# Transformer stack with two attentions, gated FFNs and convolution mixing blocks

A Trainium2 kernel in raw Bass, and a series of changes to it. Each change is traced through the code, then its result is given.

The kernel keeps the activations in SBUF as eight 128-row tiles of 512 columns and streams weight tiles through two slots, each split into a high and a low part so that the tensor engine sums three products per tile into `G[0]` or `G[1]`. The scalar engine forms the high parts, squares and activations. The vector engine does most of the emptying of `G` and forms low parts, residuals and convolution taps. The Pool engine adds squares into `ssum`, takes inverse roots, folds the modulation weights and does the remaining taps. Every engine runs its own program with `Fori` loops, and counted semaphores such as `used`, `evac`, `w_lo`, `x_lo` and `mix_lo` order one buffer's writers and readers.

## The inputs

The reference program's inputs, by name, type and shape:

~~~text
x: float32 [1, 512, 1024]
norm_mix: float32 [2, 1024]
w_qkv_a: float32 [1, 1024, 3072]
w_o_a: float32 [1, 1024, 1024]
norm_kv: float32 [1024]
w_kv: float32 [1024, 2048]
w_q_b: float32 [1, 1024, 1024]
w_o_b: float32 [1, 1024, 1024]
norm_ffn: float32 [2, 1024]
w_gate: float32 [2, 1024, 2816]
w_up: float32 [2, 1024, 2816]
w_down: float32 [2, 2816, 1024]
norm_final: float32 [1024]
c_2: float32 [1, 1024]
w_ada_2: float32 [1, 1024, 6144]
b_ada_2: float32 [1, 6144]
norm_mix_g_2: float32 [1, 1024]
w_in_2: float32 [1, 1024, 7168]
conv_short_w_2: float32 [1, 3, 1024]
w_short_out_2: float32 [1, 1024, 1024]
conv_conf_w_2: float32 [1, 31, 1024]
conv_conf_b_2: float32 [1, 1024]
conf_ln_g_2: float32 [1, 1024]
conf_ln_b_2: float32 [1, 1024]
w_conf_out_2: float32 [1, 1024, 1024]
w_o_2: float32 [1, 1024, 1024]
norm_ffn_g_2: float32 [1, 1024]
w_ffn_in_2: float32 [1, 1024, 5632]
w_ffn_out_2: float32 [1, 2816, 1024]
final_norm_g_2: float32 [1024]
~~~

## The kernel

This version passes the check below. Parts that the changes do not touch are left out, as marked.

~~~python
from contextlib import ExitStack
import numpy as np
import concourse.bass as bass
from concourse import mybir
F32 = mybir.dt.float32
F32R = mybir.dt.float32r
BF16 = mybir.dt.bfloat16
ALU = mybir.AluOpType
ACT = mybir.ActivationFunctionType
P = 128
SEQ = 512
D = 1024
KD = D // P
HEADS = 16
HD = 64
PAIRS = HEADS // 2
DFF = 2816
FT = DFF // P
PARTS = (8, 8, 6)
SHORT_K = 3
CONF_K = 31
EPS = 1e-6
LN_EPS = 1e-5
BLK = 128
NB = SEQ // BLK
NEG = -1e30
U_QKV = (0, 50)
U_WO = (12, 62)
U_FFN = (16, 66, 140)
U_CONF, U_SHORT, U_GA, U_GB, U_CO, U_OUT = 100, 108, 120, 128, 132, 136
U_END = U_FFN[2] + (2 * FT + len(PARTS) * KD) // 2
CHUNKS = ((0, 384), (384, 768), (768, 1280))
OFF_K = {3: 0, 2: 128, 1: 384, 0: 768}
OFF_Q = {0: 0, 1: 128, 2: 384, 3: 768}
TRI = 1280
C_ID, C_ONE, C_NTRI, C_NONE, C_MASK, C_PERM, C_COS, C_SIN, C_COUNT = 0, 128, 256, 384, 512, 640, 768, 1280, 1792
C_ALL = C_COUNT + TRI
V_MIX0, V_MIX1, V_KV, V_FFN0, V_FFN1, V_FIN, V_MIX2, V_CB, V_LG, V_LB, V_FFN2, V_FIN2, V_C, V_ADA = (
    0, 8, 16, 24, 32, 40, 48, 56, 64, 72, 80, 88, 96, 104)
V_SW = V_ADA + 48
V_CW = V_SW + KD * SHORT_K
V_ALL = V_CW + KD * CONF_K
M_SH1, M_SC1, M_G1, M_SH2, M_SC2, M_G2 = 0, 8, 16, 24, 32, 40
HALVES = ((range(0, 13), range(26, 28)), (range(13, 26), range(28, 31)))
ND = sum(len(a) for a, _ in HALVES)
NP_OPS = 2 * (CONF_K - ND) - 1
def constants():
# ... lines 48 to 63 left out
    t[:, C_COS:C_COS + SEQ] = np.tile(np.cos(angle), (4, 1))
    t[:, C_SIN:C_SIN + SEQ] = np.tile(np.sin(angle), (4, 1))
# ... lines 66 to 74 left out
def wait(eng, sem, value):
    if isinstance(value, int) and value <= 0:
        return
    eng.wait_ge(sem, value)
# ... lines 79 to 82 left out
def loop(eng, lo, hi, body, peel=False):
    if peel:
        body(lo)
        lo += 1
    with eng.Fori(lo, hi) as i:
        body(i)
def build_program(nc, x_t, const_d, vec_d, stream, ada_w, out_t):
    with ExitStack() as ctx:
        def sb(name, shape, dt=F32, stack=ctx):
            return stack.enter_context(nc.sbuf_tensor(name, shape, dt))
        def sem(name):
            return ctx.enter_context(nc.semaphore(name))
# ... lines 95 to 105 left out
        ssum = sb("ssum", [P, SEQ])
        sq = [sb(f"sq{s}", [P, SEQ]) for s in range(2)]
        tmp = [sb(f"tmp{s}", [P, SEQ]) for s in range(2)]
        modc = sb("modc", [P, 48])
        cs = sb("cs", [P, KD])
        small = sb("small", [P, 16])
        gmc = sb("gmc", [P, 16])
        mhalf = sb("mhalf", [P, 1])
        with ExitStack() as r:
            sph, spl, wa = sb("sph", [P, TRI], F32R, r), sb("spl", [P, TRI], F32R, r), sb("wa", [P, TRI], F32, r)
        with ExitStack() as r:
            ma, sgb = sb("ma", [P, KD, SEQ], F32, r), sb("sgb", [P, KD, SEQ], F32, r)
        x2h, x2l = sb("x2h", [P, KD, SEQ], F32R), sb("x2l", [P, KD, SEQ], F32R)
# ... lines 119 to 131 left out
        PADC = CONF_K - 1
        PADS = SHORT_K - 1
# ... lines 134 to 137 left out
        G = [ctx.enter_context(nc.psum_tensor(f"G{s}", [P, SEQ], F32)) for s in range(2)]
        Z = [ctx.enter_context(nc.psum_tensor(f"Z{s}", [P, SEQ], F32)) for s in range(3)]
        O = ctx.enter_context(nc.psum_tensor("O", [P, SEQ], F32))
        T = ctx.enter_context(nc.psum_tensor("T", [P, SEQ], F32))
        M = ctx.enter_context(nc.psum_tensor("M", [P, SEQ], F32))
# ... lines 143 to 146 left out
        evac = [sem("evac0"), sem("evac1")]
        consts = sem("consts")
        cs_ready = sem("cs_ready")
        ss_clear = sem("ss_clear")
        sq_ready, sq_added = sem("sq_ready"), sem("sq_added")
        stat = sem("stat")
        var_ready, rstd_ready = sem("var_ready"), sem("rstd_ready")
        mod_t = sem("mod_t")
        x_hi, x_lo = sem("x_hi"), sem("x_lo")
        x2_hi, x2_lo = sem("x2_hi"), sem("x2_lo")
        z_done, z_abs, z_exp, z_ln = sem("z_done"), sem("z_abs"), sem("z_exp"), sem("z_ln")
        sp_ready, sp_hi, sp_lo, cum = sem("sp_ready"), sem("sp_hi"), sem("sp_lo"), sem("cum")
        w_exp = sem("w_exp")
# ... lines 160 to 183 left out
        def f32(ap):
            return ap.bitcast(F32)
        def tile(buf, n):
            return buf[:, n, :] if isinstance(n, int) else buf[:, bass.ds(n, 1), :].rearrange("p a s -> p (a s)")
        def col(buf, n):
            return buf[:, n:n + 1] if isinstance(n, int) else buf[:, bass.ds(n, 1)]
# ... lines 190 to 266 left out
                    def step(j):
                        g = 3 * par + j
                        return U_QKV[layer] + 3 * i + g // 2, g % 2
# ... lines 270 to 307 left out
                    def values():
                        eng.wait_ge(v_tr, gp)
                        eng.activation(vn[1 - par][:, :, :].rearrange("p b d -> p (b d)"), T[:, :],
                                       ACT.Copy).then_inc(v_nat, 1)
# ... lines 312 to 358 left out
            def ffn(which, hid, last):
                u, f = U_FFN[which], FT * which
                for part, nt in enumerate(PARTS):
                    with eng.Fori(u, u + nt) as v:
                        n = v - u
                        split_hi(v + 1, 0)
                        if which < 2:
                            eng.wait_ge(evac[0], v + 1)
                            eng.activation(si[:, :], gs[:, :], ACT.Silu).then_inc(silu, 1)
                            split_hi(v + 1, 1)
                            wait_apart(eng, a_raw, n + f + 1, passed)
                            eng.activation(tile(hid, n), af[:, :], ACT.Copy).then_inc(a_hi, 1)
                        else:
                            eng.wait_ge(used, 2 * v + 1)
                            eng.wait_ge(evac[1], v)
                            eng.activation(sgt[:, :], G[0][:, :], ACT.Silu).then_inc(evac[0], 1)
                            split_hi(v + 1, 1)
                            wait_apart(eng, evac[1], v + 1, passed)
                            eng.activation(tile(hid, n), csb[:, :], ACT.Copy).then_inc(a_hi, 1)
                    u, f = u + nt, f + nt
                    if part < len(PARTS) - 1:
                        with eng.Fori(u, u + KD // 2) as v:
                            split_hi(v + 1, 0)
                            split_hi(v + 1, 1)
                    else:
                        last(u)
                    u += KD // 2
# ... lines 386 to 420 left out
                    def step(j):
                        g = 3 * par + j
                        return U_SHORT + 3 * i + g // 2, g % 2
# ... lines 424 to 463 left out
        def _(eng):
            def split_lo(u, s):
                if isinstance(u, int) and u >= U_END:
                    return
                eng.wait_ge(w_hi, 2 * u + s + 1)
                eng.tensor_tensor(wl[s][:, :, :], raw[s][:, :, :], f32(wh[s][:, :, :]), ALU.subtract).then_inc(w_lo, 1)
            def operand_lo(hi, lo, n, gain, hi_sem, lo_sem, count):
                eng.wait_ge(hi_sem, count + 1)
                eng.scalar_tensor_tensor(tile(lo, n), tile(h, n), gain, f32(tile(hi, n)), ALU.mult,
                                         ALU.subtract).then_inc(lo_sem, 1)
            def residual(u0, gate=None, x_before=None, x2_before=None, gains=None, gains2=None, last=False):
                def pair(u):
                    for s in range(2):
                        n = 2 * (u - u0) + s
                        eng.wait_ge(used, 2 * u + s + 1)
                        if gate is None:
                            eng.tensor_tensor(tile(h, n), G[s][:, :], tile(h, n), ALU.add).then_inc(evac[s], 1)
                        else:
                            eng.scalar_tensor_tensor(tile(h, n), G[s][:, :], col(modc, gate + n), tile(h, n),
                                                     ALU.mult, ALU.add).then_inc(evac[s], 1)
                        split_lo(u + 1, s)
                        if gains is not None:
# ... lines 486 to 488 left out
                            operand_lo(x2h, x2l, n, col(vec, gains2 + n), x2_hi, x2_lo, x2_before + n)
                with eng.Fori(u0, u0 + KD // 2 - last) as u:
                    pair(u)
                if last:
                    pair(u0 + KD // 2 - 1)
            def statistic(idx, eps):
                eng.wait_ge(stat, idx + 1)
                eng.tensor_scalar(tmp[0][:, :], O[:, :], 1.0 / D, eps, ALU.mult, ALU.add).then_inc(var_ready, 1)
            def attention(layer):
                base = PAIRS * layer
                def slot(i, par, gemm=True, attn=True):
                    p = 2 * i + par
                    a, gp = p - 1, p + base
                    def step(j):
                        g = 3 * par + j
                        return U_QKV[layer] + 3 * i + g // 2, g % 2
                    def project(j):
                        u, s = step(j)
                        eng.wait_ge(used, 2 * u + s + 1)
                        if j < 2:
                            wait(eng, qk_lo, 2 * gp)
                        else:
                            wait(eng, v_tr, gp)
                        if j == 0:
                            eng.scalar_tensor_tensor(qkv[j][:, :], G[s][:, :], HD ** -0.5, rstd[:, :], ALU.mult,
                                                     ALU.mult).then_inc(evac[s], 1)
                        else:
                            eng.tensor_tensor(qkv[j][:, :], G[s][:, :], rstd[:, :], ALU.mult).then_inc(evac[s], 1)
                        split_lo(u + 1, s)
                    def scores_a(hh):
# ... lines 519 to 588 left out
            def ffn(which, last):
                u, f = U_FFN[which], FT * which
                for part, nt in enumerate(PARTS):
                    def hidden(v):
                        n = v - u
                        if which < 2:
                            eng.wait_ge(used, 2 * v + 1)
                            wait(eng, silu, n + f)
                            eng.tensor_tensor(gs[:, :], G[0][:, :], rstd[:, :], ALU.mult).then_inc(evac[0], 1)
                            split_lo(v + 1, 0)
                            eng.wait_ge(used, 2 * v + 2)
                            wait(eng, a_raw, n + f)
                            eng.tensor_tensor(us[:, :], G[1][:, :], rstd[:, :], ALU.mult).then_inc(evac[1], 1)
                            split_lo(v + 1, 1)
                        else:
                            split_lo(v + 1, 0)
                            eng.wait_ge(used, 2 * v + 2)
                            eng.wait_ge(evac[0], v + 1)
                            eng.wait_ge(a_lo, n + f)
                            eng.tensor_tensor(csb[:, :], G[1][:, :], sgt[:, :], ALU.mult).then_inc(evac[1], 1)
                            split_lo(v + 1, 1)
                    loop(eng, u, u + nt, hidden, peel=which + part == 0)
                    u, f = u + nt, f + nt
                    if part < len(PARTS) - 1:
                        residual(u, gate=M_G2 if which == 2 else None)
                    else:
                        last(u)
                    u += KD // 2
            def modulated(gm, shift, hi, lo, before, x_before):
                with eng.Fori(0, KD // 2) as i:
                    for s in range(2):
                        n = 2 * i + s
                        eng.wait_ge(x_lo, n + x_before - 1)
                        eng.scalar_tensor_tensor(tmp[s][:, :], tile(h, n), col(gmc, gm + n), rstd[:, :], ALU.mult,
                                                 ALU.mult).then_inc(mod_t, 1)
                    for s in range(2):
                        n = 2 * i + s
                        eng.wait_ge(x_hi, n + x_before + 1)
                        eng.wait_ge(mod_t, n + before + 1)
                        eng.scalar_tensor_tensor(tile(lo, n), tmp[s][:, :], col(modc, shift + n), f32(tile(hi, n)),
                                                 ALU.add, ALU.subtract).then_inc(x_lo, 1)
            def taps(t, half, part, tile_i):
                ks = list(HALVES[half][0])
                cut = [0, 4, 8, len(ks)]
                for m in range(cut[part], cut[part + 1]):
# ... lines 634 to 637 left out
                    if k == 0:
                        eng.tensor_scalar(tile(acc, t), tile(src, t), weight, None, ALU.mult).then_inc(tap_d, 1)
                    else:
                        eng.wait_ge(tap_d, done_before)
                        eng.scalar_tensor_tensor(tile(acc, t), tile(src, t), weight, tile(acc, t), ALU.mult,
                                                 ALU.add).then_inc(tap_d, 1)
            def conv_end(t):
                eng.wait_ge(tap_p, NP_OPS * t + NP_OPS)
                eng.wait_ge(tap_d, ND * t + ND)
                eng.scalar_tensor_tensor(tile(acc, t), tile(acc, t), col(vec, V_CB + t), tmp[0][:, :], ALU.add,
                                         ALU.add).then_inc(u_ready, 1)
# ... lines 649 to 666 left out
            statistic(S_FFN1, EPS)
            eng.wait_ge(rstd_ready, 4)
            ffn(1, lambda u: residual(u))
            eng.wait_ge(ada_mm, 48)
            eng.tensor_tensor(modc[:, :], M[:, 0:48], vec[:, V_ADA:V_ADA + 48], ALU.add).then_inc(modc_ready, 1)
            eng.wait_ge(modc_ready, 1)
            for at, scale, gain in ((0, M_SC1, V_MIX2), (KD, M_SC2, V_FFN2)):
                eng.scalar_tensor_tensor(gmc[:, at:at + KD], modc[:, scale:scale + KD], 1.0, vec[:, gain:gain + KD],
                                         ALU.add, ALU.mult).then_inc(gmc_ready, 1)
            statistic(S_FIN, EPS)
            eng.wait_ge(rstd_ready, 5)
            for n in range(KD):
                eng.scalar_tensor_tensor(h[:, n, :], h[:, n, :], vec[:, V_FIN + n:V_FIN + n + 1], rstd[:, :],
                                         ALU.mult, ALU.mult).then_inc(y_ready, 1)
            statistic(S_MIX2, EPS)
            eng.wait_ge(rstd_ready, 6)
            eng.wait_ge(gmc_ready, 2)
            eng.wait_ge(y_ready, KD)
# ... lines 685 to 687 left out
                eng.wait_ge(evac[1], u + 1)
                eng.tensor_tensor(cin[:, bass.ds(u - U_CONF, 1), PADC:].rearrange("p a s -> p (a s)"), G[0][:, :],
                                  sgt[:, :], ALU.mult).then_inc(evac[0], 1)
                split_lo(u + 1, 0)
                split_lo(u + 1, 1)
            eng.wait_ge(evac[0], U_CONF + KD)
            def short(i):
                for par in range(2):
                    n = 2 * i + par
                    def step(j):
                        g = 3 * par + j
                        return U_SHORT + 3 * i + g // 2, g % 2
                    u, s = step(0)
                    split_lo(u + 1, s)
                    taps(i, par, 0, i)
                    uc, sc = u, s
                    u, s = step(1)
                    eng.wait_ge(evac[sc], uc + 1)
                    eng.wait_ge(used, 2 * u + s + 1)
                    wait(eng, s_lo, n)
                    eng.tensor_tensor(cv[:, PADS:], G[s][:, :], csb[:, :], ALU.mult).then_inc(evac[s], 1)
                    split_lo(u + 1, s)
                    uv, sv = u, s
                    taps(i, par, 1, i)
                    for k in range(SHORT_K):
                        weight = col(vec, SHORT_K * n + V_SW + k)
                        if k == 0:
                            eng.wait_ge(evac[sv], uv + 1)
                            eng.tensor_scalar(sq[1][:, :], cv[:, 0:SEQ], weight, None, ALU.mult).then_inc(s_tap, 1)
                        else:
                            eng.wait_ge(s_tap, SHORT_K * n + k)
                            eng.scalar_tensor_tensor(sq[1][:, :], cv[:, k:k + SEQ], weight, sq[1][:, :], ALU.mult,
                                                     ALU.add).then_inc(s_tap, 1)
                    u, s = step(2)
                    eng.wait_ge(s_tap, SHORT_K * n + SHORT_K)
                    eng.wait_ge(used, 2 * u + s + 1)
                    eng.tensor_tensor(sq[0][:, :], G[s][:, :], sq[1][:, :], ALU.mult).then_inc(evac[s], 1)
                    split_lo(u + 1, s)
                    taps(i, par, 2, i)
                    eng.wait_ge(s_hi, n + 1)
                    eng.wait_ge(evac[s], u + 1)
                    eng.tensor_tensor(tile(yl, n), sq[0][:, :], f32(tile(yh, n)), ALU.subtract).then_inc(s_lo, 1)
                conv_end(i)
            loop(eng, 0, KD // 2, short, peel=True)
            with eng.Fori(0, KD // 2) as i:
                for par in range(2):
                    u = U_GA + 2 * i + par
                    split_lo(u + 1, 0)
                    taps(i + KD // 2, par, 0, i + KD // 2)
                    taps(i + KD // 2, par, 1, i + KD // 2)
                    eng.wait_ge(used, 2 * u + 2)
                    eng.wait_ge(evac[0], u + 1)
                    eng.tensor_tensor(tile(ma, 2 * i + par), G[1][:, :], sgt[:, :], ALU.mult).then_inc(evac[1], 1)
                    split_lo(u + 1, 1)
                    taps(i + KD // 2, par, 2, i + KD // 2)
                conv_end(i + KD // 2)
            statistic(S_MEAN, 0.0)
            eng.wait_ge(var_ready, S_MEAN + 1)
            eng.wait_ge(u_ready, KD)
            with eng.Fori(U_GB, U_GB + KD // 2) as u:
                for s in range(2):
                    n = 2 * (u - U_GB) + s
                    eng.tensor_tensor(tile(acc, n), tile(acc, n), tmp[0][:, :], ALU.subtract).then_inc(centred, 1)
                    split_lo(u + 1, s)
            statistic(S_VAR, LN_EPS)
            eng.wait_ge(rstd_ready, 7)
            eng.wait_ge(centred, KD)
            def ln_lo(n):
                eng.wait_ge(u_hi, n + 1)
                eng.tensor_tensor(yl[:, n, :], acc[:, n, :], f32(yh[:, n, :]), ALU.subtract).then_inc(u_lo, 1)
            for n in range(KD):
                eng.tensor_tensor(acc[:, n, :], acc[:, n, :], rstd[:, :], ALU.mult).then_inc(ln_t, 1)
                if n >= 2:
                    ln_lo(n - 2)
            ln_lo(KD - 2)
            ln_lo(KD - 1)
            eng.wait_ge(evac[1], U_GB)
            def mix(u):
                for s in range(2):
                    n = 2 * (u - U_CO) + s
                    wait(eng, mix_lo, n - 1)
                    eng.wait_ge(used, 2 * u + s + 1)
                    eng.tensor_tensor(tmp[s][:, :], G[s][:, :], tile(sgb, n), ALU.mult).then_inc(evac[s], 1)
                    split_lo(u + 1, s)
                    eng.wait_ge(evac[s], u + 1)
                    eng.tensor_tensor(tmp[s][:, :], tmp[s][:, :], tile(ma, n), ALU.add).then_inc(mix_t, 1)
                    eng.wait_ge(mix_hi, n + 1)
                    eng.tensor_tensor(tile(xl, n), tmp[s][:, :], f32(tile(xh, n)), ALU.subtract).then_inc(mix_lo, 1)
            loop(eng, U_CO, U_CO + KD // 2, mix, peel=True)
            residual(U_OUT, gate=M_G1)
            statistic(S_FFN2, EPS)
            eng.wait_ge(rstd_ready, 8)
            modulated(KD, M_SH2, yh, yl, KD, 5 * KD)
            ffn(2, lambda u: residual(u, gate=M_G2, last=True))
            statistic(S_OUT, EPS)
            eng.wait_ge(rstd_ready, 9)
            for n in range(KD):
                eng.scalar_tensor_tensor(h[:, n, :], h[:, n, :], vec[:, V_FIN2 + n:V_FIN2 + n + 1], rstd[:, :],
                                         ALU.mult, ALU.mult).then_inc(done, 1)
        @block.gpsimd
        def _(eng):
            def clear(count):
                eng.memset(ssum[:, :], 0.0).then_inc(ss_clear, 1)
                eng.wait_ge(ss_clear, count + 1)
            def add_square(s, count):
                eng.wait_ge(sq_ready, count + 1)
                wait(eng, sq_added, count)
                eng.tensor_tensor(ssum[:, :], ssum[:, :], sq[s][:, :], ALU.add).then_inc(sq_added, 1)
            def add_round(rnd):
                with eng.Fori(0, KD // 2) as i:
                    for s in range(2):
                        add_square(s, 2 * i + s + 8 * rnd)
            def inverse_root(idx, cleared):
                eng.wait_ge(var_ready, idx + 1)
                eng.tensor_tensor(rstd[:, :], tmp[0][:, :], mhalf[:, 0:1].to_broadcast([P, SEQ]), ALU.pow)\
                   .then_inc(rstd_ready, 1)
                clear(cleared)
            def attention(layer):
                base = PAIRS * layer
                def slot(i, par, gemm=True, attn=True):
                    p = 2 * i + par
                    a, gp = p - 1, p + base
                    def lo(dst_h, dst_l, j):
                        eng.wait_ge(qk_hi, 2 * gp + j + 1)
                        eng.tensor_tensor(dst_l[par][:, :], qkv[j][:, :], f32(dst_h[par][:, :]),
                                          ALU.subtract).then_inc(qk_lo, 1)
                    def scores_a(hh):
                        for c, (x, y) in enumerate(CHUNKS):
                            eng.wait_ge(sp_hi, 3 * (2 * a + hh) + c + 1)
                            eng.tensor_tensor(spl[:, x:y], sp[:, x:y], f32(sph[:, x:y]), ALU.subtract).then_inc(sp_lo, 1)
                    def normalise_b(hh):
                        wait_apart(eng, rden, 2 * a + hh + 1, passed)
                        for b in range(NB):
                            o, w = OFF_Q[b], BLK * (b + 1)
                            eng.tensor_scalar(ez[:, o:o + w], ez[:, o:o + w], small[:, 12 + b:13 + b], None,
                                              ALU.mult).then_inc(p_norm, 1)
                    def rotate(j):
                        eng.wait_ge(rot, 2 * p + j + 1)
                        eng.tensor_tensor(qkv[j][:, :], qkv[j][:, :], con[:, C_COS:C_COS + SEQ],
                                          ALU.mult).then_inc(roped_c, 1)
                        eng.wait_ge(roped_c, 2 * p + j + 1)
                        eng.tensor_tensor(qkv[j][:, :], qkv[j][:, :], tmp[j][:, :], ALU.add).then_inc(roped, 1)
                    if layer == 0:
                        if attn:
                            scores_a(0)
                        if gemm:
                            lo(qh, ql, 0)
                        if attn:
                            scores_a(1)
                        if gemm:
                            lo(kh, kl, 1)
                    else:
                        if attn:
                            normalise_b(0)
                        if gemm:
                            rotate(0)
                            lo(qh, ql, 0)
                        if attn:
                            normalise_b(1)
                        if gemm:
                            rotate(1)
                            lo(kh, kl, 1)
                slot(0, 0, attn=False)
                with eng.Fori(0, PAIRS // 2 - 1) as i:
                    slot(i, 1)
                    slot(i + 1, 0)
                slot(PAIRS // 2 - 1, 1)
                slot(PAIRS // 2, 0, gemm=False)
            def fold_ada(which, part, rnd=None):
                def pair(idx):
                    for s in range(2):
                        j = 2 * idx + s
                        eng.wait_ge(ada_land[s], 16 * (idx + 1))
                        wait(eng, ada_sum, j)
                        eng.tensor_tensor(aprod[:, :, :], araw[s][:, :, :],
                                          cs[:, :].unsqueeze(2).to_broadcast([P, KD, P]), ALU.mult).then_inc(ada_fold, 1)
                        for m, half in enumerate((4, 2)):
                            eng.wait_ge(ada_fold, 3 * j + m + 1)
                            eng.tensor_tensor(aprod[:, 0:half, :], aprod[:, 0:half, :], aprod[:, half:2 * half, :],
                                              ALU.add).then_inc(ada_fold, 1)
                        eng.wait_ge(ada_fold, 3 * j + 3)
                        wait(eng, ada_mm, j - 1)
                        eng.tensor_tensor(asum[s][:, :], aprod[:, 0, :], aprod[:, 1, :], ALU.add).then_inc(ada_sum, 1)
                    if rnd is not None:
                        for s in range(2):
                            add_square(s, 2 * (idx - first) + s + 8 * rnd)
                first = 12 * which + 4 * part
                loop(eng, first, first + KD // 2, pair, peel=first == 0)
            def ffn(which, hid_h, hid_l, rnd):
                f = FT * which
                for part, nt in enumerate(PARTS):
                    def hidden(m):
                        n = m - f
                        if which < 2:
                            u = U_FFN[which] + sum(PARTS[:part]) + part * (KD // 2)
                            eng.wait_ge(silu, m + 1)
                            eng.wait_ge(evac[1], u + n + 1)
                            wait(eng, a_lo, m)
                            eng.tensor_tensor(af[:, :], si[:, :], us[:, :], ALU.mult).then_inc(a_raw, 1)
                            eng.wait_ge(a_hi, m + 1)
                            eng.tensor_tensor(tile(hid_l, n), af[:, :], f32(tile(hid_h, n)), ALU.subtract)\
                               .then_inc(a_lo, 1)
                        else:
                            eng.wait_ge(a_hi, m + 1)
                            eng.tensor_tensor(tile(hid_l, n), csb[:, :], f32(tile(hid_h, n)), ALU.subtract)\
                               .then_inc(a_lo, 1)
                    loop(eng, f, f + nt, hidden, peel=f == 0)
                    f += nt
                    if which < 2:
                        fold_ada(which, part, rnd if part == len(PARTS) - 1 else None)
                if which == 2:
                    add_round(rnd)
            def taps(t, half):
                for k in HALVES[half][1]:
                    m = k - ND
                    src = tile(cin[:, :, k:k + SEQ], t)
                    weight = col(vec, CONF_K * t + V_CW + k).to_broadcast([P, SEQ])
                    if m == 0:
                        wait(eng, u_ready, t)
                        eng.tensor_tensor(tmp[0][:, :], src, weight, ALU.mult).then_inc(tap_p, 1)
                    else:
                        before = NP_OPS * t + 2 * m - 1
                        eng.wait_ge(tap_p, before)
                        eng.tensor_tensor(tmp[1][:, :], src, weight, ALU.mult).then_inc(tap_p, 1)
                        eng.wait_ge(tap_p, before + 1)
                        eng.tensor_tensor(tmp[0][:, :], tmp[0][:, :], tmp[1][:, :], ALU.add).then_inc(tap_p, 1)
            def add_u(t):
                eng.wait_ge(u_ready, t + 1)
                wait(eng, u_added, t)
                eng.tensor_tensor(ssum[:, :], ssum[:, :], tile(acc, t), ALU.add).then_inc(u_added, 1)
            eng.memset(mhalf[:, :], -0.5).then_inc(ss_clear, 1)
            clear(1)
            for n in range(KD):
                add_square(n % 2, n)
            inverse_root(S_IN, 2)
            attention(0)
            add_round(Q_FFN0)
            inverse_root(S_FFN0, 3)
            eng.wait_ge(cs_ready, 1)
            ffn(0, yh, yl, Q_MID)
            inverse_root(S_MID, 4)
            attention(1)
            add_round(Q_FFN1)
            inverse_root(S_FFN1, 5)
            ffn(1, yh, yl, Q_FIN)
            inverse_root(S_FIN, 6)
            eng.memset(cin[:, :, 0:PADC], 0.0).then_inc(padded, 1)
            eng.memset(cv[:, 0:PADS], 0.0).then_inc(padded, 1)
            for n in range(KD):
                add_square(n % 2, n + 8 * Q_MIX2)
            inverse_root(S_MIX2, 7)
# ... lines 939 to 943 left out
            loop(eng, 0, KD, conv, peel=True)
            eng.wait_ge(var_ready, S_MEAN + 1)
            clear(8)
            add_round(Q_VAR)
            inverse_root(S_VAR, 9)
            add_round(Q_FFN2)
            inverse_root(S_FFN2, 10)
            ffn(2, xh, xl, Q_OUT)
            inverse_root(S_OUT, 11)
        @block.tensor
        def _(eng):
            def product(u, s, src_h, src_l, ready, before, kt=KD, ks=None):
                for k in (range(kt) if ks is None else ks):
                    if k == 0:
                        eng.wait_ge(w_lo, 2 * u + s + 1)
                        wait(eng, evac[s], u)
                    eng.wait_ge(ready, before + k + 1)
                    eng.matmul(G[s][:, :], wh[s][:, k, :], src_h[:, k, :], start=k == 0, stop=False)
                    eng.matmul(G[s][:, :], wh[s][:, k, :], src_l[:, k, :], start=False, stop=False)
                    mm = eng.matmul(G[s][:, :], wl[s][:, k, :], src_h[:, k, :], start=False, stop=k == kt - 1)
                    if k == kt - 1:
                        mm.then_inc(used, 1)
            def steps(u0, pairs, src_h, src_l, ready, before, kt=KD):
                with eng.Fori(u0, u0 + pairs) as u:
                    for s in range(2):
                        product(u, s, src_h, src_l, ready, before, kt)
            def statistic(idx, ready, count):
                eng.wait_ge(ready, count)
                eng.matmul(O[:, :], ones, ssum[:, :], start=True, stop=True).then_inc(stat, 1)
            def attention(layer):
                base = PAIRS * layer
                x_before = 2 * KD * layer
                def slot(i, par, gemm=True, attn=True):
                    p = 2 * i + par
                    a, gp, ap = p - 1, p + base, 1 - par
                    def step(j):
                        g = 3 * par + j
                        return U_QKV[layer] + 3 * i + g // 2, g % 2
                    def project(lo, hi):
                        if not gemm:
                            return
                        for j in range(3):
                            ks = range(max(lo - 8 * j, 0), min(hi - 8 * j, 8))
                            u, s = step(j)
                            if len(ks) == 0:
                                continue
                            if layer == 1 and j > 0:
                                product(u, s, x2h, x2l, x2_lo, 0, ks=ks)
                            else:
                                product(u, s, xh, xl, x_lo, x_before, ks=ks)
                    def scores(hh):
                        rows = slice(HD * hh, HD * hh + HD)
                        if hh == 0:
                            eng.wait_ge(qk_lo, 2 * gp)
                        for c in range(3):
                            strips = {0: (3, 2), 1: (1,), 2: (0,)}[c] if layer == 0 else {0: (0, 1), 1: (2,), 2: (3,)}[c]
                            for m, b in enumerate(strips):
                                blk = slice(BLK * b, BLK * b + BLK)
                                if layer == 0:
                                    o = OFF_K[b] - CHUNKS[c][0]
                                    w = SEQ - BLK * b
                                    out = Z[c][:, o:o + w]
                                    st, mv = (kh[ap], kl[ap]), (qh[ap], ql[ap])
                                    cols = slice(BLK * b, SEQ)
                                else:
                                    o = OFF_Q[b] - CHUNKS[c][0]
                                    w = BLK * (b + 1)
                                    out = Z[c][:, o:o + w]
                                    st, mv = (qh[ap], ql[ap]), (kh[ap], kl[ap])
                                    cols = slice(0, w)
                                for x, y in ((0, 0), (0, 1), (1, 0)):
                                    mm = eng.matmul(out, st[x][rows, blk], mv[y][rows, cols],
                                                    start=(m == 0 and x == 0 and y == 0), stop=False,
                                                    skip_group_check=True)
                                if layer == 0:
                                    mm = eng.matmul(out[:, 0:BLK], idb[:, :], maskb[:, :], start=False, stop=False,
                                                    skip_group_check=True)
                            mm.then_inc(z_done, 1)
# ... lines 1022 to 1035 left out
                    def transpose_b(hh):
                        eng.wait_ge(p_norm, NB * (2 * a + hh) + NB)
                        for c, strips in enumerate(((3, 2), (1,), (0,))):
                            for b in strips:
                                for q in range(b, NB):
                                    o = OFF_K[b] - CHUNKS[c][0] + BLK * (q - b)
                                    at = OFF_Q[q] + BLK * b
                                    mm = eng.transpose(Z[c][:, o:o + BLK], ez[:, at:at + BLK], ident)
                            mm.then_inc(p_tr, 1)
                    def weighted(hh):
# ... lines 1046 to 1049 left out
                        for b in (3, 2, 1, 0):
# ... lines 1051 to 1058 left out
                            mm = eng.matmul(O[rows, BLK * b:SEQ], vn[ap][:, b, rows], src, start=b == 3, stop=b == 0,
                                            skip_group_check=True)
                        mm.then_inc(pv_done, 1)
                    def values():
                        u, s = step(-1)
                        eng.wait_ge(evac[s], u + 1)
                        if layer == 1:
                            eng.wait_ge(rot, 2 * p)
                        for b in range(NB):
                            mm = eng.transpose(T[:, BLK * b:BLK * b + BLK], qkv[2][:, BLK * b:BLK * b + BLK], ident)
                        mm.then_inc(v_tr, 1)
                    def swap(j):
                        u, s = step(j)
                        eng.wait_ge(evac[s], u + 1)
                        if j == 0:
                            wait(eng, v_nat, gp)
                        else:
                            eng.wait_ge(rot, 2 * p + 1)
                        eng.matmul(T[:, :], con[:, C_PERM:C_PERM + P], qkv[j][:, :], start=True, stop=True)\
                           .then_inc(perm, 1)
                    if layer == 0:
                        if attn:
                            scores(0)
                        project(0, 8)
                        if not attn:
                            statistic(S_IN, sq_added, KD)
                        if attn:
                            cumulate(0)
                            values()
                        project(8, 12)
                        if attn:
                            weighted(0)
                            scores(1)
                        project(12, 20)
                        if attn:
                            cumulate(1)
                        project(20, 24)
                        if attn:
                            weighted(1)
                    else:
                        project(0, 4)
                        if attn:
                            scores(0)
                            values()
                        project(4, 8)
                        if not attn:
                            statistic(S_MID, sq_added, KD * (Q_MID + 1))
                        project(8, 10)
                        if attn:
                            transpose_b(0)
                        if gemm:
                            swap(0)
                        project(10, 14)
                        if attn:
                            weighted(0)
# ... lines 1114 to 1122 left out
                slot(0, 0, attn=False)
                with eng.Fori(0, PAIRS // 2 - 1) as i:
                    slot(i, 1)
                    slot(i + 1, 0)
                slot(PAIRS // 2 - 1, 1)
                slot(PAIRS // 2, 0, gemm=False)
            def ffn(which, src_h, src_l, hid_h, hid_l, x_before):
                u, f = U_FFN[which], FT * which
                for part, nt in enumerate(PARTS):
                    steps(u, nt, src_h, src_l, x_lo, x_before)
                    u += nt
                    with eng.Fori(u, u + KD // 2) as v:
                        for s in range(2):
                            product(v, s, hid_h, hid_l, a_lo, f, nt)
                            if which < 2:
                                j = 2 * (v + (12 * which + 4 * part - u)) + s
                                eng.wait_ge(ada_sum, j + 1)
                                eng.matmul(col(M, j), asum[s][:, :], ones[:, 0:1], start=True, stop=True)\
                                   .then_inc(ada_mm, 1)
                    u, f = u + KD // 2, f + nt
            eng.wait_ge(in_con, 16)
            eng.wait_ge(consts, 4)
            attention(0)
            steps(U_WO[0], 4, yh, yl, o_lo, 0)
            statistic(S_FFN0, sq_added, KD * (Q_FFN0 + 1))
            ffn(0, xh, xl, yh, yl, KD)
            attention(1)
            steps(U_WO[1], 4, yh, yl, o_lo, PAIRS)
            statistic(S_FFN1, sq_added, KD * (Q_FFN1 + 1))
            ffn(1, xh, xl, yh, yl, 3 * KD)
            statistic(S_FIN, sq_added, KD * (Q_FIN + 1))
            statistic(S_MIX2, sq_added, KD * (Q_MIX2 + 1))
            steps(U_CONF, 8 + 12, xh, xl, x_lo, 4 * KD)
            with eng.Fori(U_GA, U_GA + KD) as u:
                product(u, 0, xh, xl, x_lo, 4 * KD)
                product(u, 1, yh, yl, s_lo, 0)
            statistic(S_MEAN, u_added, KD)
            steps(U_GB, 4, xh, xl, x_lo, 4 * KD)
            statistic(S_VAR, sq_added, KD * (Q_VAR + 1))
            steps(U_CO, 4, yh, yl, u_lo, 0)
            steps(U_OUT, 4, xh, xl, mix_lo, 0)
            statistic(S_FFN2, sq_added, KD * (Q_FFN2 + 1))
            ffn(2, yh, yl, xh, xl, 5 * KD)
            statistic(S_OUT, sq_added, KD * (Q_OUT + 1))
def tiles(w):
    k, n = w.shape
    return w.reshape(k // P, P, n // P, P).transpose(2, 1, 0, 3)
def ffn_tiles(gate, up, down):
    g, u, at = tiles(gate), tiles(up), 0
    out = []
# ... lines 1173 to 1179 left out
def columns(v):
    return v.reshape(-1, P).T
def kernel(**inp):
# ... lines 1183 to 1214 left out
    args = [nc.dram_tensor(k, list(v.shape), F32, kind="ExternalInput").ap() for k, v in arrays.items()]
    args.append(nc.dram_tensor("out_t", [P, KD, SEQ], F32, kind="ExternalOutput").ap())
# ... lines 1217 to 1220 left out
~~~

## The check

Each version is built for the chip and then run in the instruction-level simulator with its race detector on. The run must end, and the outputs must be finite and agree with the reference within bounds. A version can fail by a data race (a PSUM bank conflict among them), a semaphore race, a deadlock, NaN or inf, wrong values, a read of memory that it has not written, or a refusal by the build. The simulator fills memory that was never written with NaN and refuses most reads of bytes that still belong to an earlier tile.

## Change 1, to the kernel above

~~~diff
--- before.py
+++ after.py
@@ -762,10 +762,9 @@
             ln_lo(KD - 2)
             ln_lo(KD - 1)
             eng.wait_ge(evac[1], U_GB)
-            def mix(u):
+            with eng.Fori(U_CO, U_CO + KD // 2) as u:
                 for s in range(2):
                     n = 2 * (u - U_CO) + s
-                    wait(eng, mix_lo, n - 1)
                     eng.wait_ge(used, 2 * u + s + 1)
                     eng.tensor_tensor(tmp[s][:, :], G[s][:, :], tile(sgb, n), ALU.mult).then_inc(evac[s], 1)
                     split_lo(u + 1, s)
@@ -773,7 +772,6 @@
                     eng.tensor_tensor(tmp[s][:, :], tmp[s][:, :], tile(ma, n), ALU.add).then_inc(mix_t, 1)
                     eng.wait_ge(mix_hi, n + 1)
                     eng.tensor_tensor(tile(xl, n), tmp[s][:, :], f32(tile(xh, n)), ALU.subtract).then_inc(mix_lo, 1)
-            loop(eng, U_CO, U_CO + KD // 2, mix, peel=True)
             residual(U_OUT, gate=M_G1)
             statistic(S_FFN2, EPS)
             eng.wait_ge(rstd_ready, 8)
~~~

In the vector engine's `mix` step, the change drops the wait on `mix_lo` before `tmp[s]` is rewritten and turns the peeled loop into a plain `Fori`. Two things are to be checked: whether the scalar engine's read of `tmp[s]` is finished before the multiply two tiles later overwrites it, and whether the vector engine's own subtraction into `xl` has read `tmp[s]` by then.

Step `n` multiplies into `tmp[s]` (counted on `evac[s]`), adds `ma` in place (counted on `mix_t`), and meets `eng.wait_ge(mix_hi, n + 1)` before the subtraction that reads `tmp[s]` and `f32(tile(xh, n))`. `mix_hi` announces `xh` for tile `n`, the value that the scalar engine's read of `tmp[s]` produces. That read is therefore over inside step `n`, before step `n + 2` multiplies into the same buffer.

The subtraction of step `n` is the last reader of `tmp[s]`. Step `n + 1` uses the other buffer: its multiply is queued behind that subtraction, and the step waits for it with `eng.wait_ge(evac[s], u + 1)` before its own add. The Trainium skill's PSUM page makes VectorE's queue a strict FIFO and has an attached increment fire on completion, so the subtraction has read its input before step `n + 2` issues its multiply.

The dropped wait asked for -1 and 0 in steps 0 and 1 and was skipped there. With it gone no count in the body falls below one, so a plain `Fori` from 132 to 136 needs no peeled trip.

Verdict: it passes the check.

Result: the version passed the check.

## Change 2, on top of change 1

~~~diff
--- before.py
+++ after.py
@@ -618,7 +618,6 @@
                 with eng.Fori(0, KD // 2) as i:
                     for s in range(2):
                         n = 2 * i + s
-                        eng.wait_ge(x_lo, n + x_before - 1)
                         eng.scalar_tensor_tensor(tmp[s][:, :], tile(h, n), col(gmc, gm + n), rstd[:, :], ALU.mult,
                                                  ALU.mult).then_inc(mod_t, 1)
                     for s in range(2):
@@ -691,7 +690,7 @@
                 split_lo(u + 1, 0)
                 split_lo(u + 1, 1)
             eng.wait_ge(evac[0], U_CONF + KD)
-            def short(i):
+            with eng.Fori(0, KD // 2) as i:
                 for par in range(2):
                     n = 2 * i + par
                     def step(j):
@@ -704,7 +703,6 @@
                     u, s = step(1)
                     eng.wait_ge(evac[sc], uc + 1)
                     eng.wait_ge(used, 2 * u + s + 1)
-                    wait(eng, s_lo, n)
                     eng.tensor_tensor(cv[:, PADS:], G[s][:, :], csb[:, :], ALU.mult).then_inc(evac[s], 1)
                     split_lo(u + 1, s)
                     uv, sv = u, s
@@ -728,7 +726,6 @@
                     eng.wait_ge(evac[s], u + 1)
                     eng.tensor_tensor(tile(yl, n), sq[0][:, :], f32(tile(yh, n)), ALU.subtract).then_inc(s_lo, 1)
                 conv_end(i)
-            loop(eng, 0, KD // 2, short, peel=True)
             with eng.Fori(0, KD // 2) as i:
                 for par in range(2):
                     u = U_GA + 2 * i + par
@@ -851,12 +848,11 @@
                     slot(i + 1, 0)
                 slot(PAIRS // 2 - 1, 1)
                 slot(PAIRS // 2, 0, gemm=False)
-            def fold_ada(which, part, rnd=None):
+            def fold_ada(which, part):
                 def pair(idx):
                     for s in range(2):
                         j = 2 * idx + s
                         eng.wait_ge(ada_land[s], 16 * (idx + 1))
-                        wait(eng, ada_sum, j)
                         eng.tensor_tensor(aprod[:, :, :], araw[s][:, :, :],
                                           cs[:, :].unsqueeze(2).to_broadcast([P, KD, P]), ALU.mult).then_inc(ada_fold, 1)
                         for m, half in enumerate((4, 2)):
@@ -866,21 +862,17 @@
                         eng.wait_ge(ada_fold, 3 * j + 3)
                         wait(eng, ada_mm, j - 1)
                         eng.tensor_tensor(asum[s][:, :], aprod[:, 0, :], aprod[:, 1, :], ALU.add).then_inc(ada_sum, 1)
-                    if rnd is not None:
-                        for s in range(2):
-                            add_square(s, 2 * (idx - first) + s + 8 * rnd)
                 first = 12 * which + 4 * part
                 loop(eng, first, first + KD // 2, pair, peel=first == 0)
-            def ffn(which, hid_h, hid_l, rnd):
+            def ffn(which, hid_h, hid_l, last):
                 f = FT * which
                 for part, nt in enumerate(PARTS):
-                    def hidden(m):
+                    with eng.Fori(f, f + nt) as m:
                         n = m - f
                         if which < 2:
                             u = U_FFN[which] + sum(PARTS[:part]) + part * (KD // 2)
                             eng.wait_ge(silu, m + 1)
                             eng.wait_ge(evac[1], u + n + 1)
-                            wait(eng, a_lo, m)
                             eng.tensor_tensor(af[:, :], si[:, :], us[:, :], ALU.mult).then_inc(a_raw, 1)
                             eng.wait_ge(a_hi, m + 1)
                             eng.tensor_tensor(tile(hid_l, n), af[:, :], f32(tile(hid_h, n)), ALU.subtract)\
@@ -889,12 +881,10 @@
                             eng.wait_ge(a_hi, m + 1)
                             eng.tensor_tensor(tile(hid_l, n), csb[:, :], f32(tile(hid_h, n)), ALU.subtract)\
                                .then_inc(a_lo, 1)
-                    loop(eng, f, f + nt, hidden, peel=f == 0)
                     f += nt
                     if which < 2:
-                        fold_ada(which, part, rnd if part == len(PARTS) - 1 else None)
-                if which == 2:
-                    add_round(rnd)
+                        fold_ada(which, part)
+                last()
             def taps(t, half):
                 for k in HALVES[half][1]:
                     m = k - ND
@@ -905,7 +895,6 @@
                         eng.tensor_tensor(tmp[0][:, :], src, weight, ALU.mult).then_inc(tap_p, 1)
                     else:
                         before = NP_OPS * t + 2 * m - 1
-                        eng.wait_ge(tap_p, before)
                         eng.tensor_tensor(tmp[1][:, :], src, weight, ALU.mult).then_inc(tap_p, 1)
                         eng.wait_ge(tap_p, before + 1)
                         eng.tensor_tensor(tmp[0][:, :], tmp[0][:, :], tmp[1][:, :], ALU.add).then_inc(tap_p, 1)
@@ -922,12 +911,12 @@
             add_round(Q_FFN0)
             inverse_root(S_FFN0, 3)
             eng.wait_ge(cs_ready, 1)
-            ffn(0, yh, yl, Q_MID)
+            ffn(0, yh, yl, lambda: add_round(Q_MID))
             inverse_root(S_MID, 4)
             attention(1)
             add_round(Q_FFN1)
             inverse_root(S_FFN1, 5)
-            ffn(1, yh, yl, Q_FIN)
+            ffn(1, yh, yl, lambda: add_round(Q_FIN))
             inverse_root(S_FIN, 6)
             eng.memset(cin[:, :, 0:PADC], 0.0).then_inc(padded, 1)
             eng.memset(cv[:, 0:PADS], 0.0).then_inc(padded, 1)
@@ -946,7 +935,7 @@
             inverse_root(S_VAR, 9)
             add_round(Q_FFN2)
             inverse_root(S_FFN2, 10)
-            ffn(2, xh, xl, Q_OUT)
+            ffn(2, xh, xl, lambda: add_round(Q_OUT))
             inverse_root(S_OUT, 11)
         @block.tensor
         def _(eng):
~~~

The change drops waits on `x_lo`, `s_lo`, `ada_sum`, `a_lo` and `tap_p`, unpeels two loops, and moves the last part's `add_square` calls from inside `fold_ada` to an `add_round` after it. Two things are to be checked: whether `aprod` and `tmp[1]` are rewritten only after their earlier reads, and whether the waits on `sq_added`, `ada_sum` and `ada_mm` can all be met in the new order.

In `fold_ada` the sum into `asum[s]` reads `aprod` last, and the remaining waits, on `ada_land[s]`, `ada_fold` and `ada_mm`, do not name that sum. In the Pool's `taps`, `before + 1` covers the product into `tmp[1]` but not the add that reads it. Both are faults, yet the Pool meets them only after part 0's hidden loop in the first `ffn`.

Totals at the second place are unchanged, one `ada_sum` and one `ada_mm` per `j`, eight `sq_added` per round, but totals alone do not show that the waits can all be met in the new order. That code also lies behind the hidden loop.

There, step `m` multiplies into `af` (`a_raw`), waits for `a_hi`, and subtracts with `af` as input (`a_lo`). Step `m + 1` waits for `silu` and `evac[1]`, then rewrites `af`. The vector multiply behind `evac[1]` had waited on `a_raw`, which covers the Pool's multiply of step `m`, not the subtraction queued after it. The rewrite races with that read. By the skill's GPSIMD page each core finishes its share before the next instruction, so a chip would keep the data; the detector's rule is what breaks.

Verdict: it fails with a data race.

Result: the version failed with a data race.

~~~text
RaceCondition: Single-core race (core 0)
WRITE(af) without proper synchronization with prior op READ(af) which is Pool instruction #93, but this WRITE is only synchronized with Pool instructions through #92.
Prior Instruction I-6010 :  PL TensorTensor out=[dt.float32r@yl_set:R[Pool_tmp_6017][[4096, 128], [1, 512]]] in=[dt.float32@af_set:[[512, 128], [1, 512]], dt.float32@yh_set:R[Pool_tmp_6015][[4096, 128], [1, 512]]] op=AluOpType.subtract  update:S[a_lo]++1
Current Instruction I-6008 :  PL TensorTensor wait:S[evac1]>=R[Pool_tmp_6005] out=[dt.float32@af_set:[[512, 128], [1, 512]]] in=[dt.float32@si_set:[[512, 128], [1, 512]], dt.float32@us_set:[[512, 128], [1, 512]]] op=AluOpType.mult  update:S[a_raw]++1
~~~

## Change 3, on top of change 1

~~~diff
--- before.py
+++ after.py
@@ -618,7 +618,6 @@
                 with eng.Fori(0, KD // 2) as i:
                     for s in range(2):
                         n = 2 * i + s
-                        eng.wait_ge(x_lo, n + x_before - 1)
                         eng.scalar_tensor_tensor(tmp[s][:, :], tile(h, n), col(gmc, gm + n), rstd[:, :], ALU.mult,
                                                  ALU.mult).then_inc(mod_t, 1)
                     for s in range(2):
@@ -691,7 +690,7 @@
                 split_lo(u + 1, 0)
                 split_lo(u + 1, 1)
             eng.wait_ge(evac[0], U_CONF + KD)
-            def short(i):
+            with eng.Fori(0, KD // 2) as i:
                 for par in range(2):
                     n = 2 * i + par
                     def step(j):
@@ -704,7 +703,6 @@
                     u, s = step(1)
                     eng.wait_ge(evac[sc], uc + 1)
                     eng.wait_ge(used, 2 * u + s + 1)
-                    wait(eng, s_lo, n)
                     eng.tensor_tensor(cv[:, PADS:], G[s][:, :], csb[:, :], ALU.mult).then_inc(evac[s], 1)
                     split_lo(u + 1, s)
                     uv, sv = u, s
@@ -728,7 +726,6 @@
                     eng.wait_ge(evac[s], u + 1)
                     eng.tensor_tensor(tile(yl, n), sq[0][:, :], f32(tile(yh, n)), ALU.subtract).then_inc(s_lo, 1)
                 conv_end(i)
-            loop(eng, 0, KD // 2, short, peel=True)
             with eng.Fori(0, KD // 2) as i:
                 for par in range(2):
                     u = U_GA + 2 * i + par
~~~

The change removes the vector engine's wait on `x_lo` in `modulated` and on `s_lo` in `short`, and runs the latter's body in an unpeeled `Fori`. Two things are to be checked: whether all reads of `tmp[s]` in `modulated` are finished before its next rewrite, and whether `cv`, `sq[0]` and `sq[1]` are rewritten only after the previous tile's reads.

A trip of `modulated` multiplies into `tmp[0]` and `tmp[1]`, counted on `mod_t`. Then for each `s` it waits for `x_hi` and `mod_t` and subtracts with `tmp[s]` as input, counted on `x_lo`. After the subtraction that reads `tmp[0]`, the waits left in the trip are the scalar engine's `x_hi` and a `mod_t` value reached by the multiply into `tmp[1]`, which is queued ahead of that subtraction. The removed wait, at `n + x_before - 1`, counted exactly the subtraction of tile `n - 2`. The next trip now opens with the multiply into `tmp[0]` while the newest vector instruction known to be complete is the multiply into `tmp[1]`. The read of `tmp[0]` directly behind it is uncovered, and the rewrite races with it.

In `short`, `cv` is last read by the third tap, covered by `s_tap` in the same step; the read of `sq[1]` is covered by `evac[s]`. `sq[0]` is read by the subtraction into `yl`, and the next tile waits on `evac[sv]` for a `cv` multiply queued behind it before either `sq` buffer is rewritten. This place holds, so the fault is in `modulated` alone.

Verdict: it fails with a data race.

Result: the version failed with a data race.

~~~text
RaceCondition: Single-core race (core 0)
WRITE(tmp0) without proper synchronization with prior op READ(tmp0) which is DVE instruction #770, but this WRITE is only synchronized with DVE instructions through #769.
Prior Instruction I-4110 : DVE TensorScalarPtr out=[dt.float32r@xl_set:R[DVE_tmp_4108][[4096, 128], [1, 512]]] in=[dt.float32@tmp0_set:[[512, 128], [1, 512]], dt.float32@modc_set:R[DVE_tmp_4111][[48, 128], [1, 1]], dt.float32@xh_set:R[DVE_tmp_4113][[4096, 128], [1, 512]]] op0=AluOpType.add reverse0=False op1=AluOpType.subtract reverse1=False apply_transpose=False is_tensor_scalar_addr=False is_scalar_tensor_tensor=True is_tensor_tensor_scan=False negate_second_output=False  update:S[x_lo]++1
[cut]
~~~
